# A change to a kernel

A Trainium2 kernel in Tile. Each change is traced through the code before it is run; then its result is given, and at the end why.

## The inputs

From the reference program:

~~~python
D_MODEL = 1024
BATCH = 1
SEQ = 512
DEPTH = 2
GRID_W = 64
CTX_LEN = 256
CHUNK = 64
RMS_EPS = 1e-6
MIX_W = D_MODEL
GLA_W = MIX_W // 4
GLA_HEAD_V = 64
GLA_HEADS = GLA_W // GLA_HEAD_V
GLA_HEAD_K = GLA_HEAD_V // 2
GLA_KDIM = GLA_HEADS * GLA_HEAD_K
GLA_RANK = 16
GLA_GATE_TAU = 16.0
SSD_W = MIX_W // 2
SSD_HEAD_DIM = 64
SSD_HEADS = SSD_W // SSD_HEAD_DIM
SSD_GROUPS = 2
SSD_STATE = 128
SSD_CONV_W = 5
SSD_CONV_CH = SSD_W + 2 * SSD_GROUPS * SSD_STATE
RET_W = MIX_W - GLA_W - SSD_W
RET_HEAD_DIM = 64
RET_HEADS = RET_W // RET_HEAD_DIM
ROPE_BASE = 10000.0
GLA_COLS = 2 * GLA_KDIM + 2 * GLA_W + 2 * GLA_RANK
SSD_COLS = SSD_W + SSD_CONV_CH + 2 * SSD_HEADS
RET_COLS = 4 * RET_W
IN_COLS = GLA_COLS + SSD_COLS + RET_COLS
FFN_HIDDEN = -(-8 * D_MODEL // (3 * 256)) * 256
kernel_name = "hybrid_gla_ssd_retention_dit_block"
_drawn_inputs = setup_inputs
def setup_inputs(seed: int = 0) -> dict:
    key = jax.random.key(seed)
    ks = jax.random.split(key, 24)
    f32 = jnp.float32
    nrm = lambda k, shape, s: jax.random.normal(k, shape, f32) * s
    gain = lambda k, shape: 1.0 + 0.05 * jax.random.normal(k, shape, f32)
    D = D_MODEL
    dt = jnp.exp(jax.random.uniform(ks[17], (DEPTH, 2, SSD_HEADS), f32)
                 * (math.log(0.1) - math.log(0.001)) + math.log(0.001))
    return {
        "x": nrm(ks[0], (BATCH, SEQ, D), 1.0),
        "c": nrm(ks[1], (BATCH, D), 1.0),
        "ctx": nrm(ks[2], (BATCH, CTX_LEN, D), 1.0),
        "c_ctx": nrm(ks[3], (D,), 1.0),
        "ada_w": nrm(ks[4], (DEPTH, D, 6 * D), D ** -0.5),
        "ada_b": nrm(ks[5], (DEPTH, 6 * D), 0.02),
        "norm_mix_pre": gain(ks[6], (DEPTH, D)),
        "norm_mix_post": gain(ks[7], (DEPTH, D)),
        "norm_ffn_pre": gain(ks[8], (DEPTH, D)),
        "norm_ffn_post": gain(ks[9], (DEPTH, D)),
        "w_in": nrm(ks[10], (DEPTH, D, IN_COLS), D ** -0.5),
        "w_out": nrm(ks[11], (DEPTH, MIX_W, D), MIX_W ** -0.5),
        "gla_gate_up": nrm(ks[12], (DEPTH, 2, GLA_RANK, GLA_KDIM), GLA_RANK ** -0.5),
        "gla_gate_b": nrm(ks[13], (DEPTH, 2, GLA_KDIM), 0.1),
        "gla_norm": gain(ks[14], (DEPTH, GLA_W)),
        "ssd_conv_w": nrm(ks[15], (DEPTH, SSD_CONV_W, SSD_CONV_CH), SSD_CONV_W ** -0.5),
        "ssd_conv_b": nrm(ks[16], (DEPTH, SSD_CONV_CH), 0.02),
        "ssd_dt_bias": dt + jnp.log(-jnp.expm1(-dt)),
        "ssd_a_log": jnp.log(jax.random.uniform(ks[18], (DEPTH, 2, SSD_HEADS), f32, 1.0, 16.0)),
        "ssd_d": gain(ks[19], (DEPTH, SSD_HEADS)),
        "ssd_norm": gain(ks[20], (DEPTH, SSD_W)),
        "ret_norm": gain(ks[21], (DEPTH, RET_W)),
        "ffn_w13": nrm(ks[22], (DEPTH, D, 2 * FFN_HIDDEN), D ** -0.5),
        "ffn_w2": nrm(ks[23], (DEPTH, FFN_HIDDEN, D), FFN_HIDDEN ** -0.5),
    }
def setup_inputs(seed=0):
    import zlib
    import numpy as np
    out = dict(_drawn_inputs(seed))
    spreads = {}
    factors = {'gla_gate_b': 2.769,
     'gla_norm': 3.218,
     'ssd_conv_b': 4.548,
     'ssd_d': 8.0,
     'ret_norm': 3.39}
    for name, (base, spread) in spreads.items():
        noise = np.random.default_rng([zlib.crc32(name.encode()), seed]).standard_normal(out[name].shape)
        drawn = base * np.exp(spread * noise) if base else spread * noise
        out[name] = __import__('jax').numpy.asarray(drawn.astype(out[name].dtype))
    for name, factor in factors.items():
        out[name] = (out[name] * factor).astype(out[name].dtype)
    return out
~~~

## The kernel

This version passes the check below. Parts that the changes do not touch are left out, as marked.

~~~python
from contextlib import ExitStack
import numpy as np
import concourse.bacc as bacc
import concourse.bass as bass
import concourse.tile as tile
from concourse import mybir
from concourse._compat import with_exitstack
from concourse.bass_utils import run_bass_kernel_spmd
F32 = mybir.dt.float32
F32R = mybir.dt.float32r
U8 = mybir.dt.uint8
AF = mybir.ActivationFunctionType
ALU = mybir.AluOpType
AX = mybir.AxisListType
PSUM = bass.MemoryType.PSUM
DRAM = bass.MemoryType.DRAM
D = 1024
TL, TC = 512, 256
T = TL + TC
NL = 2
FF = 2816
NF = FF // 128
EPS = 1e-6
LAT = (0, TL)
CTX = (TL, TC)
LEVELS = [64, 32, 16, 8, 4, 2, 1]
C_SSD, C_RET = 800, 2352
def _constants():
# ... lines 29 to 50 left out
    cols = np.tile(np.arange(64), TL // 64).astype(np.float32)
# ... lines 52 to 69 left out
CST, COFF, MSK = _constants()
NC0 = COFF["ident"][1]
@with_exitstack
def tile_backbone(ctx: ExitStack, tc: tile.TileContext, a: dict, out: bass.AP, dbg=None):
    nc = tc.nc
    V, S, G, PE, DMA = nc.vector, nc.scalar, nc.gpsimd, nc.tensor, nc.sync
    dbg = dbg or {}
    pp = ctx.enter_context(tc.tile_pool(name="pp", bufs=1))
    wp = ctx.enter_context(tc.tile_pool(name="wp", bufs=4))
    dp = ctx.enter_context(tc.tile_pool(name="dp", bufs=1, space=DRAM))
    psm = ctx.enter_context(tc.tile_pool(name="psm", bufs=2, space=PSUM))
    psx = ctx.enter_context(tc.tile_pool(name="psx", bufs=5, space=PSUM))
    psa = ctx.enter_context(tc.tile_pool(name="psa", bufs=1, space=PSUM))
    def mm():
        return psm.tile([128, 512], F32, tag="mm", name="mm")
    def px():
        return psx.tile([128, 512], F32, tag="px", name="px")
    def pt(pool, tag, shape, dt=F32, bufs=None):
        kw = {} if bufs is None else {"bufs": bufs}
        return pool.tile(shape, dt, tag=tag, name=tag, **kw)
    def pool(name, bufs=1, side="left"):
        return tc.tile_pool(name=name, bufs=bufs, side=side, reuse_waits="tile")
# ... lines 92 to 99 left out
    def C(k, shape=None, **ax):
        o, n = COFF[k]
        v = cst[0][:, o:o + n] if o < NC0 else cst[1][:, o - NC0:o - NC0 + n]
        return v.rearrange(shape, **ax) if shape else v
# ... lines 104 to 106 left out
    hp = ctx.enter_context(tc.tile_pool(name="hp", bufs=2))
    def hpair():
        t = [pt(hp, "H", [128, 8, T], F32R) for _ in range(2)]
        return t, [h.bitcast(F32) for h in t]
    H = {}
    H["t"], H["f"] = hpair()
    gts = pt(dp, "gts", [NL, 2, 2, D])
    xsd = pt(dp, "xsd", [T, D])
    gds = [pt(dp, f"gd{l}", [16, T]) for l in range(NL)]
    vds = [pt(dp, f"vd{l}", [T, 512]) for l in range(NL)]
    rds = [pt(dp, f"rd{l}", [T, 512]) for l in range(NL)]
    yds = [pt(dp, f"yd{l}", [T, 512]) for l in range(NL)]
    qds = [pt(dp, f"qd{l}", [T, 512]) for l in range(NL)]
    hds = [pt(dp, f"hd{l}", [NF, 128, T if l + 1 < NL else TL]) for l in range(NL)]
    sil = pt(pp, "sil", [128, 8, 32])
    V.memset(sil, 0.0)
    pcs = mm()
    PE.transpose(pcs[:, :16], crow, ident[:16, :16])
    ccol = pt(pp, "ccol", [128, 2, 16])
    V.tensor_copy(ccol[:, 0], pcs[:, :16])
    S.activation(ccol[:, 1], ccol[:, 0], AF.Tanh, scale=0.5)
    V.scalar_tensor_tensor(ccol[:, 1], ccol[:, 1], 1.0, ccol[:, 0], ALU.add, ALU.mult)
    V.tensor_scalar_mul(sil[:, :, 0:2], ccol[:, 1].rearrange("p (r k) -> p k r", r=2), 0.5)
# ... lines 130 to 162 left out
    def ada_load(ap, l, kind, part, nparts, k0, bufs):
        w = 1024 // nparts
        c0 = 1024 * kind + w * part
        raw = pt(ap, "araw", [128, nparts, w], bufs=bufs)
        DMA.dma_start(raw, kblk(a["ada_w"][l, 128 * k0:128 * (k0 + nparts), c0:c0 + w]))
        return raw
    def ada_step(ps, raw, kb, g_w):
        first = None
        for g in range(4):
            args = ps[32 * g:32 * g + 32, :g_w], sil[:, kb, :], raw[:, g_w * g:g_w * g + g_w]
            if first is None:
                first = PE.matmul(*args, start=kb == 0, stop=kb == 7)
            else:
                with tc.high_priority(offset=2000), tc.issue_after(first.ins):
                    PE.matmul(*args, start=kb == 0, stop=kb == 7)
# ... lines 178 to 208 left out
    def ada_half(ap, kind, part):
        ps = px()
        for k0 in range(0, 8, 2):
            raw = ada_load(ap, 0, kind, part, 2, k0, 8)
            for q in range(2):
                ada_step(ps, raw[:, q], k0 + q, 128)
        ada_finish(ap, 0, kind, part, 2, ps, 8)
    NRAW = 3
    class Ada:
        def __init__(self, ap, tasks):
            self.ap = ap
            self.todo = [(l, kind, kb) for l, kind in tasks for kb in range(8)]
            self.raws = []
        def some(self, n):
            for _ in range(min(n, len(self.todo))):
                while len(self.raws) < min(NRAW, len(self.todo)):
                    l, kind, kb = self.todo[len(self.raws)]
                    self.raws.append(ada_load(self.ap, l, kind, 0, 1, kb, NRAW))
                l, kind, kb = self.todo.pop(0)
                if kb == 0:
                    self.ps = psa.tile([128, 512], F32, tag="pa", name="pa")
                ada_step(self.ps, self.raws.pop(0)[:, 0], kb, 256)
                if kb == 7:
                    ada_finish(self.ap, l, kind, 0, 1, self.ps, NRAW)
    def kblk(src):
        return src.rearrange("(k p) n -> p k n", p=128)
    def rstd(np_, src, n, scale, eps):
        t = pt(np_, "rs", [128, 4], bufs=6)[:, :n]
        V.tensor_scalar(t, src, scale, eps, ALU.mult, ALU.add)
        G.tensor_tensor(t, t, half[:, :n], ALU.pow)
        return t
    def mean_sq(np_, pieces):
        ss = pt(np_, "ss", [128, 2], bufs=4)
        o = 0
        sq = pt(np_, "y", [128, D])
# ... lines 244 to 254 left out
    def pre_norm(np_, l, k, tb, x, whole=None, pos=0):
        r = 0 if tb < 4 else 1
        rs = mean_sq(np_, [x])
# ... lines 258 to 280 left out
    def x_tile(np_, xin, bufs=2):
        x = pt(np_, "x", [128, D], bufs=bufs)
        DMA.dma_start(x, xin)
        return x
    def post_norm(np_, pieces, x, gw, dst, cut=False):
        rs = mean_sq(np_, pieces)
# ... lines 287 to 299 left out
    def load_gw(gp, np_, l, w, rs_):
        gw = pt(gp, "gw", [128, 2, D], bufs=1)
        wpt = pt(np_, "xn", [128, D])
        src = a["norm_mix_post"] if w == 0 else a["norm_ffn_post"]
        DMA.dma_start(wpt, src[l:l + 1, :].to_broadcast([128, D]))
        for r in rs_:
            DMA.dma_start(gw[:, r], gts[l, w, r:r + 1, :].to_broadcast([128, D]))
            G.tensor_tensor(gw[:, r], gw[:, r], wpt, ALU.mult)
        return gw
    specs = []
    state = {"next": 0, "units": {}}
    def add(name, shape, srcs, prem=None, hook=None):
        specs.append((name, shape, srcs, prem, hook))
        return len(specs) - 1
    def wtile(hp, tag, shape):
        n = int(np.prod(shape[1:]))
        dims = " ".join(f"d{j}" for j in range(len(shape) - 1))
        kw = {f"d{j}": shape[j + 1] for j in range(len(shape) - 1)}
        dt = F32 if tag == "raw" else F32R
        t = pt(hp, tag, [128, 2048], dt, bufs=1) if tag == "raw" else pt(hp, tag, [128, 1024], dt)
        return t[:, :n].rearrange(f"p ({dims}) -> p {dims}", **kw)
    def split(hp, src, shape, lo_engine):
        hi, lo = wtile(hp, "whi", shape), wtile(hp, "wlo", shape)
        S.copy(hi, src)
        lo_engine.tensor_tensor(lo, src, hi.bitcast(F32), ALU.subtract)
        return hi, lo
# ... lines 326 to 351 left out
    def load13(i, srcs):
        F = state["F"]
        f = srcs["f"]
        raw = wtile(F if f % 2 else wp, "raw", [128, 4, 512])
        def fetch(q):
            DMA.dma_start(raw[:, q:q + 2].rearrange("p s (k n) -> p (s k) n", n=128), srcs[q])
# ... lines 358 to 379 left out
        return {n: tuple(t[q][:, o].rearrange("p (k n) -> p k n", n=128) for q in range(2))
                for n, (t, o) in at.items()}
    def get(i, ahead=1):
        while state["next"] <= min(i + ahead, len(specs) - 1):
            j = state["next"]
            if specs[j][0] == "wo" and j > i:
                break
            load(j)
            state["next"] += 1
        return state["units"].pop(i)
    allsl = slice(None)
    def w_unit(name, src, c0, n, prem=None):
        return add(name, [128, 8, n], [((allsl,), kblk(src[:, c0:c0 + n]))], prem)
    U = [dict() for _ in range(NL)]
    GROUPS = [2, 4, 4, 4, 4, 4]
    for l in range(NL):
        wi = a["w_in"][l]
        u = U[l]
        u["small"] = add("small", [128, 8, 80],
                         [((allsl, allsl, slice(0, 32)), kblk(wi[:, 768:800])),
                          ((allsl, allsl, slice(64, 80)), kblk(wi[:, 2336:2352]))],
                         hook=lambda raw: G.memset(raw[:, :, 32:64], 0.0))
        u["xbc"] = {j: w_unit("xbc", wi, 1312 + 256 * j, 256) for j in (2, 3, 0, 1)}
        u["z"] = [w_unit("z", wi, 800 + 256 * j, 256) for j in range(2)]
        u["gqk"] = w_unit("gqk", wi, 0, 256)
        u["rk"] = w_unit("rk", wi, C_RET + 256, 256)
        u["rq"] = w_unit("rq", wi, C_RET, 256)
        u["rv"] = w_unit("rv", wi, C_RET + 512, 256)
        u["gv"] = w_unit("gv", wi, 256, 256)
        u["gr"] = w_unit("gr", wi, 512, 256)
        u["rg"] = w_unit("rg", wi, C_RET + 768, 256)
        u["wo"] = [w_unit("wo", a["w_out"][l], 256 * j, 256, l) for j in range(4)]
        u["w13"], u["w2"] = {}, {}
        w13 = a["ffn_w13"][l]
        NA = 3 if l + 1 < NL else 4
        u["NA"] = NA
        def add13(f, gate_only, late):
            return add("w13", None, {"f": f, "gate_only": gate_only, "late": late,
                                     0: kblk(w13[:, FF + 128 * f:FF + 128 * f + 128]),
                                     2: kblk(w13[:, 128 * f:128 * f + 128])})
        u["w13a"] = [add13(f, True, False) for f in range(NA)]
        for f in range(NF):
            u["w13"][f] = add13(f, False, f < NA)
        u["passes"] = [(j, range(6 if l + 1 < NL else 4)) for j in range(2)]
        for pi, (j, _) in enumerate(u["passes"]):
            f0 = 0
            for gi, gn in enumerate(GROUPS):
                u["w2"][gi, pi] = add("w2", [128, gn, 512],
                                      [((allsl,), kblk(a["ffn_w2"][l, 128 * f0:128 * (f0 + gn),
                                                                   512 * j:512 * j + 512]))])
                f0 += gn
    def gemm3(ps, lhs, rhs, n):
        hi, lo = lhs
        rh, rl = rhs
        for k in range(n):
            for p, (x, y) in enumerate(((hi, rh), (hi, rl), (lo, rh))):
                PE.matmul(ps, x(k), y(k), start=(k == 0 and p == 0), stop=(k == n - 1 and p == 2))
    def gemm_a(unit, csl, m, seg, cut=False):
        t0, n = seg
        ps = mm()
        w = [(lambda k, t=t: t(k)[:, csl]) for t in unit]
        step = 256 if cut else n
        for o in range(0, n, step):
            h = [(lambda k, t=t: t[:, k, t0 + o:t0 + o + step]) for t in H["t"]]
            gemm3(ps[:m, o:o + step], w, h, 8)
        return ps
    def gemm_b(ps, unit, h, nk=8):
        gemm3(ps, h, unit, nk)
    def at_tb(tb):
        return [(lambda k, t=t: t[:, k, 128 * tb:128 * tb + 128]) for t in H["t"]]
    def heads(ap):
        return ap.rearrange("p d (h e) -> p d h e", e=64)
    def per_head(m, n):
        return m.unsqueeze(1).unsqueeze(3).to_broadcast([128, n, m.shape[1], 64])
    def bc(ap, n):
        return ap.unsqueeze(2).to_broadcast([ap.shape[0], ap.shape[1], n])
    with pool("n0") as n0:
        xa = pt(n0, "xa", [128, 6, D])
        xT = pt(n0, "xT", [128, 8, T])
        def x_first(tb):
            src = a["x"][0] if tb < 4 else a["ctx"][0]
            DMA.dma_start(xa[:, tb], src[128 * (tb % 4):128 * (tb % 4) + 128, :])
        def x_in(tb):
            x = xa[:, tb]
            rs = mean_sq(n0, [x])
            V.tensor_scalar_mul(x, x, rs)
            for j in range(2):
                ps = px()
                for q in range(4):
                    PE.transpose(ps[:, 128 * q:128 * q + 128], x[:, 512 * j + 128 * q:512 * j + 128 * q + 128],
                                 ident)
                dst = xT[:, 4 * j:4 * j + 4, 128 * tb:128 * tb + 128]
                (S.copy if j == 0 else V.tensor_copy)(dst, ps.rearrange("p (k f) -> p k f", f=128))
# ... lines 473 to 493 left out
    for l in range(NL):
# ... lines 495 to 499 left out
        tbs_all = [4, 5, 0, 1, 2, 3]
        tbs_out = [0, 1, 2, 3] if last else tbs_all
# ... lines 502 to 510 left out
        kgf, kgb, rdec, hsel = C("kgf"), C("kgb"), C("rdec"), C("hsel")
        cosc = C("cos", "p (t f) -> p t f", t=4)
        sinc = C("sin", "p (t f) -> p t f", t=4)
        mx = ctx.enter_context(ExitStack())
        Ms = mx.enter_context(pool(f"Ms{l}", side="right"))
        gx = ctx.enter_context(ExitStack())
        M = gx.enter_context(pool(f"M{l}", side="right"))
        gqk = pt(M, "gqk", [128, 2, T])
        GG = pt(M, "GG", [128, 2, T])
        def proj_b(nm, tbs, evac):
            un = get(u[nm])
            for tb in tbs:
                ps = mm()
                gemm_b(ps[:, :256], un, at_tb(tb))
                evac(tb, ps[:, :256])
        with ExitStack() as sx:
            Sp = sx.enter_context(pool(f"S{l}"))
            CB = pt(Sp, "CB", [128, 4, T])
            xs = pt(Sp, "xs", [128, 6, 512])
            dtc = pt(Sp, "dtc", [128, 6, 16])
            gcol = pt(Sp, "gcol", [128, 6, 16])
            eG = pt(Sp, "eG", [128, 6, 16])
            ngc = pt(Sp, "ngc", [128, 6, 8])
            decx = pt(Sp, "decx", [128, 6, 16])
            wcol = pt(Sp, "wcol", [128, 6, 16])
            scx = sx.enter_context(ExitStack())
            Sc = scx.enter_context(pool(f"Sc{l}"))
            with pool(f"Sa{l}") as Sa:
                un = get(u["small"])
                lr = pt(Sa, "lr", [32, T])
                dtx = pt(Sa, "dtx", [80, T])
                dte = pt(Sa, "dte", [80, T])
                R = slice(64, 80)
# ... lines 544 to 613 left out
            with scx:
# ... lines 615 to 619 left out
                for fb in (4, 5, 6, 7, 0, 1, 2, 3):
# ... lines 621 to 630 left out
                    cw = lambda k: cl[:, 16 + 8 * k + fb:17 + 8 * k + fb]
                    S.activation(acc[:, :w], xp[:, 0:w], AF.Identity, bias=cl[:, 56 + fb:57 + fb], scale=cw(0))
                    for k in range(1, 5):
                        V.scalar_tensor_tensor(acc[:, :w], xp[:, k:k + w], cw(k), acc[:, :w],
                                               ALU.mult, ALU.add)
                    th = pt(Sc, "th", [128, T + 4], bufs=2)
                    S.activation(th[:, :w], acc[:, :w], AF.Tanh)
                    dst = CB[:, fb - 4] if fb >= 4 else pt(Sc, "xf", [128, T], bufs=2)
                    for t0, n in segs:
# ... lines 640 to 642 left out
                    if fb < 4:
                        ps = [px(), px()]
                        for tb in range(6):
                            PE.transpose(ps[tb // 4][:, 128 * (tb % 4):128 * (tb % 4) + 128],
                                         dst[:, 128 * tb:128 * tb + 128], ident)
                        fs = slice(128 * fb, 128 * fb + 128)
                        S.copy(xs[:, 0:4, fs], ps[0].rearrange("p (b f) -> p b f", f=128))
                        S.copy(xs[:, 4:6, fs], ps[1][:, :256].rearrange("p (b f) -> p b f", f=128))
            Zp = sx.enter_context(pool(f"Z{l}", side="right"))
            z = pt(Zp, "z", [128, 6, 512])
            for j in range(2):
                un = get(u["z"][j])
                for tb in tbs_out:
                    ps = mm()
                    gemm_b(ps[:, :256], un, at_tb(tb))
                    S.copy(z[:, tb, 256 * j:256 * j + 256], ps[:, :256])
            with pool(f"Sb{l}") as Sb, tc.high_priority(offset=300):
                def ssd_state(tb, d, cur):
                    pst, pstb = px(), px()
                    for g in range(2):
                        PE.transpose(pstb[:, 128 * g:128 * g + 128], CB[:, g, 128 * tb:128 * tb + 128], ident)
                    bt = pt(Sb, "bt", [128, 256], bufs=1)
                    S.copy(bt, pstb[:, :256])
                    xw = pt(Sb, "xw", [128, 512], bufs=2)
                    G.tensor_tensor(xw.rearrange("p (h e) -> p h e", h=8),
                                    xs[:, tb].rearrange("p (h e) -> p h e", h=8),
                                    bc(wcol[:, tb, 8 * d:8 * d + 8], 64), ALU.mult)
                    for g in range(2):
                        PE.matmul(pst[:, 256 * g:256 * g + 256], bt[:, 128 * g:128 * g + 128],
                                  xw[:, 256 * g:256 * g + 256], start=True, stop=True)
                    nst = pt(Sb, "sst" if d == 0 else "sbt", [128, 512], bufs=2 if d == 0 else 4)
                    if cur is None:
                        S.copy(nst, pst)
                    else:
                        G.tensor_tensor(nst.rearrange("p (h e) -> p h e", h=8),
                                        cur.rearrange("p (h e) -> p h e", h=8),
                                        bc(decx[:, tb, 8 * d:8 * d + 8], 64), ALU.mult)
                        V.tensor_tensor(nst, nst, pst, ALU.add)
                    return nst
                def ssd_out(tb, Sf, Sbw):
# ... lines 683 to 687 left out
                    for g in range(2):
                        Rt = pt(Sb, "Rt", [128, 2, 4, 128], bufs=2)
                        for d in range(2):
                            DMA.dma_start(Rt[:, d], gds[l][8 * d + 4 * g:8 * d + 4 * g + 4, tsl]
                                          .unsqueeze(0).to_broadcast([128, 4, 128]))
                        cbm = pt(Sb, "cbm", [128, 2, 128], bufs=2)
                        V.tensor_tensor(cbm, cb[:, 128 * g:128 * g + 128].unsqueeze(1).to_broadcast([128, 2, 128]),
                                        tri, ALU.mult)
                        W = pt(Sb, "W", [128, 4, 128], bufs=2)
                        E = pt(Sb, "E", [128, 4, 128], bufs=2)
                        for h in range(4):
                            hh = 4 * g + h
                            S.activation(E[:, h], Rt[:, 1, h], AF.Identity, bias=ngc[:, tb, hh:hh + 1])
                            V.scalar_tensor_tensor(E[:, h], Rt[:, 0, h], gcol[:, tb, hh:hh + 1],
                                                   E[:, h], ALU.subtract, ALU.min)
                        S.activation(E, E, AF.Exp)
                        for h in range(4):
                            hh = 4 * g + h
                            S.mul(W[:, h], cbm[:, 1], dtc[:, tb, 8 + hh:9 + hh])
                            V.scalar_tensor_tensor(W[:, h], cbm[:, 0], dtc[:, tb, hh:hh + 1],
                                                   W[:, h], ALU.mult, ALU.add)
                        (V if g else G).tensor_tensor(W, W, E, ALU.mult)
                        for h in range(4):
                            hh = 4 * g + h
                            PE.matmul(yi[:, 64 * hh:64 * hh + 64], W[:, h],
                                      xs[:, tb, 64 * hh:64 * hh + 64], start=True, stop=True)
                    y = pt(Sb, "y", [128, 512], bufs=2)
                    yv = y.rearrange("p (h e) -> p h e", h=8)
                    G.tensor_tensor(yv, xs[:, tb].rearrange("p (h e) -> p h e", h=8),
                                    bc(dsk[l], 64), ALU.mult)
                    V.tensor_tensor(y, y, yi, ALU.add)
                    if Sf is not None or Sbw is not None:
                        for d, st in enumerate((Sf, Sbw)):
                            if st is None:
                                continue
                            yx = px()
                            for g in range(2):
                                PE.matmul(yx[:, 256 * g:256 * g + 256], CB[:, 2 + g, tsl],
                                          st[:, 256 * g:256 * g + 256], start=True, stop=True)
                            y1 = pt(Sb, "y1", [128, 512], bufs=2)
                            V.tensor_tensor(y1.rearrange("p (h e) -> p h e", h=8),
                                            yx.rearrange("p (h e) -> p h e", h=8),
                                            bc(eG[:, tb, 8 * d:8 * d + 8], 64), ALU.mult)
                            (V if d else G).tensor_tensor(y, y, y1, ALU.add)
                    tz = pt(Sb, "y1", [128, 512], bufs=2)
                    S.activation(tz, z[:, tb], AF.Tanh, scale=0.5)
                    V.scalar_tensor_tensor(tz, tz, 1.0, z[:, tb], ALU.add, ALU.mult)
                    V.tensor_tensor(z[:, tb], y, tz, ALU.mult)
                    ss = pt(Sb, "ss", [128, 1], bufs=4)
                    S.activation(tz, z[:, tb], AF.Square, accum_out=ss)
                    rs = rstd(Sb, ss, 1, 1.0 / 512, 4 * EPS)
                    V.tensor_scalar_mul(z[:, tb], z[:, tb], rs)
                    DMA.dma_start(yds[l][tsl, :], z[:, tb])
                ada = Ada(adp, [(l, kind) for kind in range(2, 6)] + ([] if last else [(l + 1, 0), (l + 1, 1)]))
                sf = sb = None
                for tbs in ([4, 5], [0, 1, 2, 3]):
                    need = tbs[0] in tbs_out
                    ent = {}
                    for tb in tbs[::-1]:
# ... lines 747 to 749 left out
                    for tb in tbs:
                        if need:
                            ssd_out(tb, sf, ent[tb])
                        if tb != 3:
                            sf = ssd_state(tb, 0, sf)
            un = get(u["gqk"])
            for j in range(2):
                for t0, n in (segs_out if j == 0 else segs_all):
                    ps = gemm_a(un, slice(128 * j, 128 * j + 128), 128, (t0, n))
                    if j == 0:
                        S.mul(gqk[:, j, t0:t0 + n], ps[:, :n], 32.0 ** -0.5)
                    else:
                        S.copy(gqk[:, j, t0:t0 + n], ps[:, :n])
        def to_dram(dr, c0, mode=None):
            def evac(tb, ps):
                sg = pt(Ms, "stg", [128, 256], bufs=2)
                if mode == "center":
                    mu = pt(Ms, "mu", [128, 4], bufs=4)
                    pv = ps.rearrange("p (h e) -> p h e", h=4)
                    V.tensor_reduce(mu, pv, AX.X, ALU.add)
                    V.tensor_scalar_mul(mu, mu, 1.0 / 64)
                    V.tensor_tensor(sg.rearrange("p (h e) -> p h e", h=4), pv, bc(mu, 64), ALU.subtract)
                else:
                    S.copy(sg, ps)
                if mode == "rope" and tb < 4:
                    for j in range(2):
                        v = sg[:, 128 * j:128 * j + 128].rearrange("p (h a f) -> p h a f", h=2, a=2)
                        t = pt(Ms, "rope", [128, 2, 2, 2, 32], bufs=1)
                        for q, cs in enumerate((cosc, sinc)):
                            G.tensor_tensor(t[:, q], v, cs[:, tb].unsqueeze(1).unsqueeze(1)
                                            .to_broadcast([128, 2, 2, 32]), ALU.mult)
                        V.tensor_tensor(v[:, :, 0], t[:, 0, :, 0], t[:, 1, :, 1], ALU.subtract)
                        V.tensor_tensor(v[:, :, 1], t[:, 0, :, 1], t[:, 1, :, 0], ALU.add)
                DMA.dma_start(dr[128 * tb:128 * tb + 128, c0:c0 + 256], sg)
            return evac
        proj_b("rk", tbs_all, to_dram(qds[l], 256, "rope"))
        proj_b("rq", tbs_out, to_dram(qds[l], 0, "rope"))
        ada.some(6)
        proj_b("rv", tbs_all, to_dram(vds[l], 256, "center"))
        ada.some(8)
        rx = ctx.enter_context(ExitStack())
        tok = lambda dr: dr.rearrange("(b p) n -> p b n", p=128)
        M2 = rx.enter_context(pool(f"M2{l}"))
        vvg = pt(M2, "vvg", [128, 6, 512])
        qst = ctx.enter_context(ExitStack())
        Q = qst.enter_context(pool(f"Q{l}", side="right"))
# ... lines 796 to 799 left out
        else:
            DMA.dma_start(qk, tok(qds[l]))
        DMA.dma_start(vvg[:, :, 256:512], tok(vds[l])[:, :, 256:512])
        Rp = qst.enter_context(pool(f"R{l}", side="right"))
        def ret_kv(tb):
            ps = px()
# ... lines 806 to 821 left out
        def ret_step(tb, d, cur):
            st = rkv[tb][:, d]
            if cur is not None:
                for pr in range(2):
                    V.scalar_tensor_tensor(st[:, pr], cur[:, pr], rdec[:, pr:pr + 1], st[:, pr],
                                           ALU.mult, ALU.add)
            return st
        def ret_out(tb, sf, sb):
# ... lines 830 to 840 left out
            A = pt(Rp, "rA", [128, 4, 128], bufs=2)
# ... lines 842 to 896 left out
        def gla_levels(t0, start):
# ... lines 898 to 900 left out
            A = pt(Gp, f"A{t0}", [128, 4, n], bufs=1)
            for li, s in enumerate(LEVELS):
                XX = pt(Gl, "XX", [128, 2, n], bufs=2)
# ... lines 904 to 938 left out
        def gla_kv(tb):
            g, i = (gc, tb - 4) if tb >= 4 else (gl, tb)
            ps = px()
            ds = [d for d in range(2) if tb != (3, 0)[d]]
            for d in ds:
                PE.matmul(ps[:, 256 * d:256 * d + 256], g["kwt"][d][:, 128 * i:128 * i + 128], vvg[:, tb, 0:256],
                          start=True, stop=True)
            kv = pt(Gs, f"gkv{tb}", [128, 2, 256], bufs=1)
            dsl = slice(ds[0], ds[-1] + 1)
            V.tensor_tensor(heads(kv[:, dsl]), heads(ps.rearrange("p (d f) -> p d f", d=2)[:, dsl]),
                            per_head(C("bdg"), len(ds)), ALU.mult)
            return kv
        def gla_step(tb, d, cur):
            g, i = (gc, tb - 4) if tb >= 4 else (gl, tb)
            st = gkv[tb][:, d]
            if cur is not None:
                V.scalar_tensor_tensor(st, cur, g["dec"][d][:, i:i + 1], st, ALU.mult, ALU.add)
            return st
# ... lines 957 to 974 left out
        def ret_gen():
            def st(tb, nxt):
                rkv[tb] = ret_kv(tb)
                if nxt is not None:
                    rb[nxt] = ret_step(tb, 1, rb[tb])
# ... lines 980 to 984 left out
            for tb in (4, 5, 0, 1, 2, 3):
# ... lines 986 to 992 left out
                if tb != 3:
                    rf = ret_step(tb, 0, rf)
                if tb in tbs_out:
                    yield
        ret = ret_gen()
        def pump(n=1):
            for _ in range(n):
                next(ret, None)
# ... lines 1001 to 1005 left out
        gla_levels(0, 2)
        gla_levels(256, 1)
        gls.close()
        pump(100)
        qst.close()
        gx.close()
        proj_b("gv", tbs_all, to_dram(vds[l], 0))
        DMA.dma_start(vvg[:, :, 0:256], tok(vds[l])[:, :, 0:256])
        Gs = gst.enter_context(pool(f"Gs{l}"))
        wop = rx.enter_context(pool(f"wo{l}", bufs=4, side="right"))
        gtp = rx.enter_context(pool(f"gt{l}", bufs=2, side="right"))
        wos = []
        def load_wo():
            j = len(wos)
            load(u["wo"][j], hp=None if j < 2 else wop)
            state["next"] = u["wo"][j] + 1
            wos.append(state["units"].pop(u["wo"][j]))
        fr = {}
        def front_load(tb):
            tsl = slice(128 * tb, 128 * tb + 128)
            gt = pt(gtp, "gt", [128, 512])
            ys = pt(gtp, "ys", [128, 512])
            DMA.dma_start(gt, rds[l][tsl, :])
            DMA.dma_start(ys, yds[l][tsl, :])
            fr[tb] = gt, ys
        gkv, gb = {}, {5: None}
        def gst_(tb, nxt):
            gkv[tb] = gla_kv(tb)
            if nxt is not None:
                gb[nxt] = gla_step(tb, 1, gb[tb])
        gst_(5, 4)
        gst_(4, 3)
        gf = None
        for tb in (4, 5, 0, 1, 2, 3):
            if tb == 0:
                for t in (3, 2, 1, 0):
                    gst_(t, t - 1 if t else None)
            if tb in tbs_out:
                g, i = (gc, tb - 4) if tb >= 4 else (gl, tb)
                gla_out(g, i, tb, gf, gb[tb])
                ada.some(4)
            if tb != 3:
                gf = gla_step(tb, 0, gf)
        proj_b("gr", tbs_out, to_dram(rds[l], 0))
        proj_b("rg", tbs_out, to_dram(rds[l], 256))
        load_wo()
        load_wo()
        front_load(tbs_out[0])
        load_wo()
        front_load(tbs_out[1])
        load_wo()
        ada.some(len(ada.todo) - 12)
        gst.close()
        nps = rx.enter_context(pool(f"nw{l}", bufs=2))
        gw = load_gw(nps, nps, l, 0, [0] if last else [0, 1])
        oT = pt(hp, "H", [128, 3, 2, 8, 128], F32R)
        oTf = oT.bitcast(F32)
        tot = sum(n for _, n in segs_out)
        whole = pt(hp, "H", [128, 8, tot])
        def out_front(pos, tb):
            o = pos % 3
            tsl = slice(128 * tb, 128 * tb + 128)
            if tb not in fr:
                front_load(tb)
            gt, ys = fr[tb]
            S.activation(gt, gt, AF.Silu)
            sq = pt(gtp, "gsq", [128, 512], bufs=1)
            S.activation(sq, vvg[:, tb], AF.Square)
            ss = pt(gtp, "hss", [128, 8], bufs=4)
            V.tensor_reduce(ss, sq.rearrange("p (h e) -> p h e", h=8), AX.X, ALU.add)
            V.tensor_scalar(ss, ss, 1.0 / 64, EPS, ALU.mult, ALU.add)
            G.tensor_tensor(ss, ss, half, ALU.pow)
            G.tensor_tensor(gt, vvg[:, tb], gt, ALU.mult)
            gv8 = gt.rearrange("p (h e) -> p h e", h=8)
            V.tensor_tensor(gv8, gv8, bc(ss, 64), ALU.mult)
            if "ssd" in dbg and l == dbg["l"]:
                DMA.dma_start(dbg["gla"][tsl, :], gt[:, 0:256])
                DMA.dma_start(dbg["ret"][tsl, :], gt[:, 256:512])
                DMA.dma_start(dbg["ssd"][tsl, :], ys)
            srcs = [gt[:, 128 * j:128 * j + 128] for j in range(4)]
            zs = [ys[:, 128 * j:128 * j + 128] for j in range(4)]
            srcs = srcs[:2] + zs + srcs[2:]
            for q0 in (0, 4):
                ps = mm()
                for q in range(4):
                    PE.transpose(ps[:, 128 * q:128 * q + 128], srcs[q0 + q], ident)
                pv = ps.rearrange("p (b f) -> p b f", f=128)
                S.copy(oT[:, o, 0, q0:q0 + 4], pv)
                V.tensor_tensor(oT[:, o, 1, q0:q0 + 4], pv, oTf[:, o, 0, q0:q0 + 4], ALU.subtract)
            po = [px(), px()]
            for j in range(4):
# ... lines 1097 to 1099 left out
        def out_back(pos, tb, po):
            tsl = slice(128 * tb, 128 * tb + 128)
            if l == 0:
                src = (a["x"][0] if tb < 4 else a["ctx"][0])[128 * (tb % 4):128 * (tb % 4) + 128, :]
            else:
                src = xsd[tsl, :]
            x = post_norm(nps, po, x_tile(nps, src), gw[:, 0 if tb < 4 else 1], xsd[tsl, :])
            pre_norm(nps, l, 2, tb, x, whole, pos)
        prev = None
        for pos, tb in enumerate(tbs_out):
# ... lines 1110 to 1121 left out
        NA = u["NA"]
        hview = hds[l].rearrange("f p t -> p f t")
        def hid_load(hr, f, q=None):
            DMA.dma_start(hr, hview[:, f:f + 2])
        def hid_split(hr, hi, lo):
            for q in range(2):
                S.copy(hi[:, q], hr[:, q])
                (G if q else V).tensor_tensor(lo[:, q], hr[:, q], hi[:, q].bitcast(F32), ALU.subtract)
            return hi, lo
        early = {}
        fx = ctx.enter_context(ExitStack())
        HR = fx.enter_context(pool(f"HR{l}", side="right"))
        FB = fx.enter_context(pool(f"FB{l}", side="right"))
        with pool(f"F{l}") as F:
# ... lines 1136 to 1142 left out
            rhs |= {f"t{q + 1}": (thi[:, q], tlo[:, q]) for q in range(4)}
            def rsplit(nm, src, cs, eng):
                hi, lo = (x[:, :, cs] for x in rhs[nm])
                S.copy(hi, src)
                eng.tensor_tensor(lo, src, hi.bitcast(F32), ALU.subtract)
# ... lines 1148 to 1165 left out
            def prod(ps, un, wn, rn, first):
                w, r = un[wn], rhs[rn]
                for k in range(4):
                    for p, (x, y) in enumerate(((0, 0), (0, 1), (1, 0))):
                        PE.matmul(ps[:, :hn], w[x][:, k], r[y][:, k], start=first and k == 0 and p == 0,
                                  stop=k == 3 and p == 2, skip_group_check=True)
            def ut(tag, bufs=2):
                return pt(F, tag, [128, hn], bufs=bufs)
            def up_first(pa, un):
                prod(pa, un, "a11", "b11", True)
                uu = ut("uu", NA + 1)
                S.copy(uu, pa[:, :hn])
                return uu
            def up_gate(pa, un):
                prod(pa, un, "a12", "b21", False)
                g1 = ut("g1", NA + 1)
                S.activation(g1, pa[:, :hn], AF.Silu)
                return g1
# ... lines 1184 to 1228 left out
            def acc_tiles(pi):
                if pi == 0:
                    return [psa.tile([128, 512], F32, tag="pa", name="pa")] + [px() for _ in range(npos - 1)]
                return [mm(), mm()] + [px() for _ in range(npos - 2)]
            def down(ps, hh, un, k0, pos, f):
                lh = [(lambda k, q=q: hh[q][:, k, 128 * pos:128 * pos + 128]) for q in range(2)]
                rh = [(lambda k, t=t: t(k0 + k)) for t in un]
                for k in range(2):
                    for p, (x, y) in enumerate(((0, 0), (0, 1), (1, 0))):
                        PE.matmul(ps, lh[x](k), rh[y](k), start=f + k == 0 and p == 0,
                                  stop=f + k == NF - 1 and p == 2, skip_group_check=True)
# ... lines 1240 to 1249 left out
            def hid_pair(f):
                hr = pt(Dp, "hr", [128, 2, tot], bufs=2)
                hid_load(hr, f)
                return hid_split(hr, *(pt(Dp, t, [128, 2, tot], F32R, bufs=3) for t in ("hidhi", "hidlo")))
# ... lines 1254 to 1262 left out
                def ffn_back(pos, ps):
                    tb = tbs_out[pos]
                    tsl = slice(128 * tb, 128 * tb + 128)
                    dst = out[0, tsl, :] if last else xsd[tsl, :]
                    cut = last and pos == npos - 1
                    x = xs[pos] if last else x_tile(nf, xsd[tsl, :])
                    x = post_norm(nf, [y0[:, pos], ps], x, gw[:, 0 if tb < 4 else 1], dst, cut)
                    if not last:
                        pre_norm(nf, l + 1, 0, tb, x)
# ... lines 1272 to 1302 left out
NAMES = ["x", "c", "ctx", "c_ctx", "ada_w", "ada_b", "norm_mix_pre", "norm_mix_post", "norm_ffn_pre",
         "norm_ffn_post", "w_in", "w_out", "gla_gate_up", "gla_gate_b", "gla_norm", "ssd_conv_w",
         "ssd_conv_b", "ssd_dt_bias", "ssd_a_log", "ssd_d", "ssd_norm", "ret_norm", "ffn_w13", "ffn_w2"]
def kernel(**inputs):
# ... lines 1307 to 1310 left out
    aps = {k: nc.dram_tensor(f"{k}_dram", list(v.shape), mybir.dt.from_np(v.dtype),
                             kind="ExternalInput").ap() for k, v in arrays.items()}
    out = nc.dram_tensor("out_0_dram", [1, TL, D], F32, kind="ExternalOutput").ap()
# ... lines 1314 to 1319 left out
~~~

## The check

Each version is built for the chip and then run in the instruction-level simulator with its race detector on. The run must end, and the outputs must be finite and agree with the reference within bounds. A version can fail by a data race, a semaphore race, a deadlock, NaN or inf, wrong values, a read of memory that it has not written, or a refusal by the build. The simulator fills memory that was never written with NaN and refuses most reads of bytes that still belong to an earlier tile. Tile gives a tile its slot at its first write; tiles of one tag take their slots in the order in which the code first writes them, while other ready work may be reordered; a deadlock over slots is found when the kernel is built.

## Change 1, to the kernel above

~~~diff
--- before.py
+++ after.py
@@ -116,6 +116,7 @@
     vds = [pt(dp, f"vd{l}", [T, 512]) for l in range(NL)]
     rds = [pt(dp, f"rd{l}", [T, 512]) for l in range(NL)]
     yds = [pt(dp, f"yd{l}", [T, 512]) for l in range(NL)]
+    zds = [pt(dp, f"zd{l}", [T, 512]) for l in range(NL)]
     qds = [pt(dp, f"qd{l}", [T, 512]) for l in range(NL)]
     hds = [pt(dp, f"hd{l}", [NF, 128, T if l + 1 < NL else TL]) for l in range(NL)]
     sil = pt(pp, "sil", [128, 8, 32])
@@ -395,19 +396,23 @@
     for l in range(NL):
         wi = a["w_in"][l]
         u = U[l]
+        if l > 0:
+            u["gv"] = w_unit("gv", wi, 256, 256)
         u["small"] = add("small", [128, 8, 80],
                          [((allsl, allsl, slice(0, 32)), kblk(wi[:, 768:800])),
                           ((allsl, allsl, slice(64, 80)), kblk(wi[:, 2336:2352]))],
                          hook=lambda raw: G.memset(raw[:, :, 32:64], 0.0))
         u["xbc"] = {j: w_unit("xbc", wi, 1312 + 256 * j, 256) for j in (2, 3, 0, 1)}
-        u["z"] = [w_unit("z", wi, 800 + 256 * j, 256) for j in range(2)]
         u["gqk"] = w_unit("gqk", wi, 0, 256)
         u["rk"] = w_unit("rk", wi, C_RET + 256, 256)
         u["rq"] = w_unit("rq", wi, C_RET, 256)
         u["rv"] = w_unit("rv", wi, C_RET + 512, 256)
-        u["gv"] = w_unit("gv", wi, 256, 256)
+        if l == 0:
+            u["gv"] = w_unit("gv", wi, 256, 256)
         u["gr"] = w_unit("gr", wi, 512, 256)
         u["rg"] = w_unit("rg", wi, C_RET + 768, 256)
+        for j in range(2):
+            u[f"z{j}"] = w_unit("z", wi, 800 + 256 * j, 256)
         u["wo"] = [w_unit("wo", a["w_out"][l], 256 * j, 256, l) for j in range(4)]
         u["w13"], u["w2"] = {}, {}
         w13 = a["ffn_w13"][l]
@@ -523,6 +528,30 @@
                 ps = mm()
                 gemm_b(ps[:, :256], un, at_tb(tb))
                 evac(tb, ps[:, :256])
+        def to_dram(dr, c0, mode=None):
+            def evac(tb, ps):
+                sg = pt(Ms, "stg", [128, 256], bufs=2)
+                if mode == "center":
+                    mu = pt(Ms, "mu", [128, 4], bufs=4)
+                    pv = ps.rearrange("p (h e) -> p h e", h=4)
+                    V.tensor_reduce(mu, pv, AX.X, ALU.add)
+                    V.tensor_scalar_mul(mu, mu, 1.0 / 64)
+                    V.tensor_tensor(sg.rearrange("p (h e) -> p h e", h=4), pv, bc(mu, 64), ALU.subtract)
+                else:
+                    S.copy(sg, ps)
+                if mode == "rope" and tb < 4:
+                    for j in range(2):
+                        v = sg[:, 128 * j:128 * j + 128].rearrange("p (h a f) -> p h a f", h=2, a=2)
+                        t = pt(Ms, "rope", [128, 2, 2, 2, 32], bufs=1)
+                        for q, cs in enumerate((cosc, sinc)):
+                            G.tensor_tensor(t[:, q], v, cs[:, tb].unsqueeze(1).unsqueeze(1)
+                                            .to_broadcast([128, 2, 2, 32]), ALU.mult)
+                        V.tensor_tensor(v[:, :, 0], t[:, 0, :, 0], t[:, 1, :, 1], ALU.subtract)
+                        V.tensor_tensor(v[:, :, 1], t[:, 0, :, 1], t[:, 1, :, 0], ALU.add)
+                DMA.dma_start(dr[128 * tb:128 * tb + 128, c0:c0 + 256], sg)
+            return evac
+        if l > 0:
+            proj_b("gv", tbs_all, to_dram(vds[l], 0))
         with ExitStack() as sx:
             Sp = sx.enter_context(pool(f"S{l}"))
             CB = pt(Sp, "CB", [128, 4, T])
@@ -648,14 +677,6 @@
                         fs = slice(128 * fb, 128 * fb + 128)
                         S.copy(xs[:, 0:4, fs], ps[0].rearrange("p (b f) -> p b f", f=128))
                         S.copy(xs[:, 4:6, fs], ps[1][:, :256].rearrange("p (b f) -> p b f", f=128))
-            Zp = sx.enter_context(pool(f"Z{l}", side="right"))
-            z = pt(Zp, "z", [128, 6, 512])
-            for j in range(2):
-                un = get(u["z"][j])
-                for tb in tbs_out:
-                    ps = mm()
-                    gemm_b(ps[:, :256], un, at_tb(tb))
-                    S.copy(z[:, tb, 256 * j:256 * j + 256], ps[:, :256])
             with pool(f"Sb{l}") as Sb, tc.high_priority(offset=300):
                 def ssd_state(tb, d, cur):
                     pst, pstb = px(), px()
@@ -711,7 +732,7 @@
                             hh = 4 * g + h
                             PE.matmul(yi[:, 64 * hh:64 * hh + 64], W[:, h],
                                       xs[:, tb, 64 * hh:64 * hh + 64], start=True, stop=True)
-                    y = pt(Sb, "y", [128, 512], bufs=2)
+                    y = pt(Sb, "y", [128, 512], bufs=3)
                     yv = y.rearrange("p (h e) -> p h e", h=8)
                     G.tensor_tensor(yv, xs[:, tb].rearrange("p (h e) -> p h e", h=8),
                                     bc(dsk[l], 64), ALU.mult)
@@ -729,15 +750,7 @@
                                             yx.rearrange("p (h e) -> p h e", h=8),
                                             bc(eG[:, tb, 8 * d:8 * d + 8], 64), ALU.mult)
                             (V if d else G).tensor_tensor(y, y, y1, ALU.add)
-                    tz = pt(Sb, "y1", [128, 512], bufs=2)
-                    S.activation(tz, z[:, tb], AF.Tanh, scale=0.5)
-                    V.scalar_tensor_tensor(tz, tz, 1.0, z[:, tb], ALU.add, ALU.mult)
-                    V.tensor_tensor(z[:, tb], y, tz, ALU.mult)
-                    ss = pt(Sb, "ss", [128, 1], bufs=4)
-                    S.activation(tz, z[:, tb], AF.Square, accum_out=ss)
-                    rs = rstd(Sb, ss, 1, 1.0 / 512, 4 * EPS)
-                    V.tensor_scalar_mul(z[:, tb], z[:, tb], rs)
-                    DMA.dma_start(yds[l][tsl, :], z[:, tb])
+                    DMA.dma_start(yds[l][tsl, :], y)
                 ada = Ada(adp, [(l, kind) for kind in range(2, 6)] + ([] if last else [(l + 1, 0), (l + 1, 1)]))
                 sf = sb = None
                 for tbs in ([4, 5], [0, 1, 2, 3]):
@@ -760,28 +773,6 @@
                         S.mul(gqk[:, j, t0:t0 + n], ps[:, :n], 32.0 ** -0.5)
                     else:
                         S.copy(gqk[:, j, t0:t0 + n], ps[:, :n])
-        def to_dram(dr, c0, mode=None):
-            def evac(tb, ps):
-                sg = pt(Ms, "stg", [128, 256], bufs=2)
-                if mode == "center":
-                    mu = pt(Ms, "mu", [128, 4], bufs=4)
-                    pv = ps.rearrange("p (h e) -> p h e", h=4)
-                    V.tensor_reduce(mu, pv, AX.X, ALU.add)
-                    V.tensor_scalar_mul(mu, mu, 1.0 / 64)
-                    V.tensor_tensor(sg.rearrange("p (h e) -> p h e", h=4), pv, bc(mu, 64), ALU.subtract)
-                else:
-                    S.copy(sg, ps)
-                if mode == "rope" and tb < 4:
-                    for j in range(2):
-                        v = sg[:, 128 * j:128 * j + 128].rearrange("p (h a f) -> p h a f", h=2, a=2)
-                        t = pt(Ms, "rope", [128, 2, 2, 2, 32], bufs=1)
-                        for q, cs in enumerate((cosc, sinc)):
-                            G.tensor_tensor(t[:, q], v, cs[:, tb].unsqueeze(1).unsqueeze(1)
-                                            .to_broadcast([128, 2, 2, 32]), ALU.mult)
-                        V.tensor_tensor(v[:, :, 0], t[:, 0, :, 0], t[:, 1, :, 1], ALU.subtract)
-                        V.tensor_tensor(v[:, :, 1], t[:, 0, :, 1], t[:, 1, :, 0], ALU.add)
-                DMA.dma_start(dr[128 * tb:128 * tb + 128, c0:c0 + 256], sg)
-            return evac
         proj_b("rk", tbs_all, to_dram(qds[l], 256, "rope"))
         proj_b("rq", tbs_out, to_dram(qds[l], 0, "rope"))
         ada.some(6)
@@ -1009,7 +1000,8 @@
         pump(100)
         qst.close()
         gx.close()
-        proj_b("gv", tbs_all, to_dram(vds[l], 0))
+        if l == 0:
+            proj_b("gv", tbs_all, to_dram(vds[l], 0))
         DMA.dma_start(vvg[:, :, 0:256], tok(vds[l])[:, :, 0:256])
         Gs = gst.enter_context(pool(f"Gs{l}"))
         wop = rx.enter_context(pool(f"wo{l}", bufs=4, side="right"))
@@ -1025,8 +1017,8 @@
             tsl = slice(128 * tb, 128 * tb + 128)
             gt = pt(gtp, "gt", [128, 512])
             ys = pt(gtp, "ys", [128, 512])
+            DMA.dma_start(ys, yds[l][tsl, :])
             DMA.dma_start(gt, rds[l][tsl, :])
-            DMA.dma_start(ys, yds[l][tsl, :])
             fr[tb] = gt, ys
         gkv, gb = {}, {5: None}
         def gst_(tb, nxt):
@@ -1048,6 +1040,8 @@
                 gf = gla_step(tb, 0, gf)
         proj_b("gr", tbs_out, to_dram(rds[l], 0))
         proj_b("rg", tbs_out, to_dram(rds[l], 256))
+        for j in range(2):
+            proj_b(f"z{j}", tbs_out, to_dram(zds[l], 256 * j))
         load_wo()
         load_wo()
         front_load(tbs_out[0])
@@ -1068,10 +1062,17 @@
             if tb not in fr:
                 front_load(tb)
             gt, ys = fr[tb]
+            zt = pt(gtp, "zt", [128, 512], bufs=1)
+            DMA.dma_start(zt, zds[l][tsl, :])
             S.activation(gt, gt, AF.Silu)
-            sq = pt(gtp, "gsq", [128, 512], bufs=1)
+            S.activation(zt, zt, AF.Silu)
+            V.tensor_tensor(ys, ys, zt, ALU.mult)
+            sy = pt(Ms, "sy", [128, 1], bufs=4)
+            S.activation(zt, ys, AF.Square, accum_out=sy)
+            S.mul(ys, ys, rstd(Ms, sy, 1, 1.0 / 512, EPS))
+            sq = zt
             S.activation(sq, vvg[:, tb], AF.Square)
-            ss = pt(gtp, "hss", [128, 8], bufs=4)
+            ss = pt(Ms, "hss", [128, 8], bufs=4)
             V.tensor_reduce(ss, sq.rearrange("p (h e) -> p h e", h=8), AX.X, ALU.add)
             V.tensor_scalar(ss, ss, 1.0 / 64, EPS, ALU.mult, ALU.add)
             G.tensor_tensor(ss, ss, half, ALU.pow)
~~~

### Trace

1. The diff, hunk by hunk.
- `zds`: a new DRAM tile `zd{l}` of [768, 512] per layer, its own tag.
- Units: `gv` becomes the first unit of layer 1 and keeps its place in layer 0; the list `u["z"]` becomes `u["z0"]`, `u["z1"]` after `rg`.
- `to_dram` moves above the SSD block; layer 1 runs `proj_b("gv", ...)` there, through tag `stg` of `Ms` into `vds[1][:, 0:256]`.
- The `Z{l}` pool (12 KiB per partition, right side) and the z projection are removed.
- `ssd_out`: `y` goes from 2 to 3 slots; gating and norm are removed; `y` goes straight to `yds`.
- The late `gv` projection now runs only for layer 0.
- `front_load`: the two DMAs change places.
- After `rg`, z0 and z1 go through `to_dram` into `zds`.
- `out_front`: new `zt` (gtp, 1 slot), `sy` and `rs` (Ms); `gsq` becomes an alias of `zt`; `hss` moves to `Ms`.

2. Unit order. `get(i)` loads every spec up to i+1 and pops i, so uses must follow spec order. Layer 0 specs: small, xbc 2, 3, 0, 1, gqk, rk, rq, rv, gv, gr, rg, z0, z1, wo. The printed gets run small, gqk, rk, rq, rv, gv, gr, rg, z0, z1. Layer 1: gv, small, xbc, gqk, rk, rq, rv, gr, rg, z0, z1. The first get is `proj_b("gv", ...)`, then `get(u["small"])`. The two orders agree. `xbc` uses fb 4..7 then 0..3, matching (2, 3, 0, 1), though the get itself is left out.

3. Does prefetch at the new boundaries break? `get(z1)` looks at wo 0 and stops at `if specs[j][0] == "wo" and j > i: break`. `state["next"]` is then wo 0, and `load_wo` loads it and sets next to the following index. This boundary formerly stood behind `rg`. At the layer seam the last w2 of layer 0 prefetches gv instead of small. Its shape [128, 8, 256] is that of any projection unit, so it holds 2048 elements against 1024-element `whi` tiles: two of four slots, if `load` (left out) cuts it in halves. w2 with 4x512 also holds two. Small (640 elements) needs two more, available when the last w2 matmuls finish; those precede it and need nothing from gv. No cycle shows.

4. Is layer 1's early gv projection fed by the right H? It reads `H["t"]` through `at_tb(tb)` for 4, 5, 0, 1, 2, 3. The next code, `get(u["small"])` and its gemm, needs the same H for layer 1, and lines 495 to 510, where setup stands, precede both. gv therefore reads the H that small would read. `to_dram` closes over `Ms`, `cosc`, `sinc`, `bc`, all defined above the new place.

5. Is `vds[1]` read correctly? The columns 0:256 are written at the top and 256:512 by `proj_b("rv", ...)`. Loads `vvg[:, :, 256:512]` and, later, `vvg[:, :, 0:256]` cover the two halves. Each is behind its writers in program order, on one DRAM tile that Tile tracks. All six token blocks are written through `tbs_all`, so no unwritten row is read. In layer 0 the gv line remains in the old position. Closed.

6. `stg` slots. Two slots of [128, 256]; each gv or z trip writes by `S.copy(sg, ps)` and frees when its DMA finishes. For z, layer 0 makes 12 trips and layer 1 makes 8, each needing only an earlier DMA to end. PSUM comes from `mm()` with two banks, freed by the copy. No later instruction is waited for.

7. SSD output. `y` is written by `G.tensor_tensor(yv, ...)`, added to with `yi` on V (a legal PSUM read), then with `y1` on G or V in place. The DMA reads the last version. GpSimd still reads only SBUF operands. The third slot costs 2048 bytes, while the 12 KiB of Z are gone during that phase. The `tz` use of tag `y1` disappears with its whole chain, leaving no reader in the printed lines. The code of `ssd_out` at 683 to 687 is left out; the printed lines use no z there after the change.

8. Is z available when used? `zds[l]` columns 0:256 come from z0, 256:512 from z1, rows for `tbs_out`. `out_front` reads row block tb in `tbs_out`, both halves. In layer 1 rows 512:768 stay unwritten and are never requested, as tb is 0..3. H is still the normal pair: `oT` and `whole`, which take the tag `H` again, are traced after z1. Slot waits then put their first writes behind the z matmuls too. Closed.

9. The arithmetic. Before: (tanh(z/2)+1)·z = 2·silu(z), so y·2silu(z) was divided by sqrt(4m + 4EPS), with m the mean square of y·silu(z). Now y·silu(z) is divided by sqrt(m + EPS): `rstd(Ms, sy, 1, 1.0 / 512, EPS)`. Equal; the factor 2 leaves both places. The Trainium skill's page "ScalarE: Activation LUTs" lists Silu among the functions and says table loads are placed by the compiler; the kernel already used it on `gt`.

10. `zt` by hand, one slot. Trip 0: DMA writes; Silu in place; V multiplies `ys` by it; Square of `ys` overwrites it with `accum_out=sy`; Square of `vvg` overwrites it again; `tensor_reduce` reads. Does the overwrite destroy a needed value? Silu(z) is last read by the V multiply, and `sy` is separate, so no. Trip 1's DMA waits for trip 0's reduce, whose inputs are all earlier. The final trip is the same. Could that waiting DMA block its own release on the SP queue? The reduce needs trip 0's loads, traced before it, and not trip 1's.

11. The row scale. `sy` [128, 1] is written by the accumulator; V forms scale and eps into `rs`; G raises to `half`; `S.mul(ys, ys, rs)` takes a [128, 1] scalar, the form already used with `dtc`. The skill warns in "VectorE: DVE Perf Modes" that a same-engine read after write needs a semaphore; Tile tracks these tile dependencies, and Square to V to G to S crosses engines. The transposes read `ys` slices afterward. Closed.

12. `ys` and `gt` slots. Two each, order inside each tag is unchanged by the exchange. Tag `ys` is now written by V and S after its DMA, but its last readers are still the transposes in the same trip. `yds` is written long before.

13. Is `Ms` still open in `out_front`? `mx.close()` is not printed; `Ms` lies beneath `wop` and `gtp` on the right stack, which `out_front` uses. Closing it beforehand would break the stack order, so it stays. At 32-byte slots the growth is 4·32 for `sy`, 6·32 for `rs`, 4·32 for `hss`: 448 bytes, and `gtp` loses the same `hss`. `zt` replaces `gsq` at equal size. The phase totals cannot be formed from the printed lines.

14. Weighing. No fault follows from any printed line. The riskiest access is the z projection delayed to the end of the mixer, with its DRAM return; `DMA.dma_start(zt, zds[l][tsl, :])` stands after both `proj_b(f"z{j}", ...)` loops and H is not replaced before them. What remains open is 448 bytes of `Ms` in an unseen total and hidden references to the old order. The forecast is a pass.

Verdict before the run: it passes the check (chance of passing: 83 in 100).

### Result

The version passed the check. It also gave the right result on a Trainium2 chip.

## Why change 1 passed

A near version was refused by the build:

~~~text
ValueError: Not enough space for pool "gt0" with 14.4375 kb per partition, max_allocated=0 in MemoryType.SB. There was 12 kb per partition left
  Pool allocated at kernel.py:1008
  line 1316, in kernel: tile_backbone(tc, aps, out)
~~~

From that version to this one:

~~~diff
--- before.py
+++ after.py
@@ -1018,9 +1018,7 @@
             gt = pt(gtp, "gt", [128, 512])
             ys = pt(gtp, "ys", [128, 512])
-            zt = pt(gtp, "zt", [128, 512])
             DMA.dma_start(ys, yds[l][tsl, :])
             DMA.dma_start(gt, rds[l][tsl, :])
-            DMA.dma_start(zt, zds[l][tsl, :])
-            fr[tb] = gt, ys, zt
+            fr[tb] = gt, ys
         gkv, gb = {}, {5: None}
         def gst_(tb, nxt):
@@ -1064,14 +1062,16 @@
             if tb not in fr:
                 front_load(tb)
-            gt, ys, zt = fr[tb]
+            gt, ys = fr[tb]
+            zt = pt(gtp, "zt", [128, 512], bufs=1)
+            DMA.dma_start(zt, zds[l][tsl, :])
             S.activation(gt, gt, AF.Silu)
             S.activation(zt, zt, AF.Silu)
             V.tensor_tensor(ys, ys, zt, ALU.mult)
-            sy = pt(gtp, "sy", [128, 1], bufs=4)
+            sy = pt(Ms, "sy", [128, 1], bufs=4)
             S.activation(zt, ys, AF.Square, accum_out=sy)
-            S.mul(ys, ys, rstd(gtp, sy, 1, 1.0 / 512, EPS))
-            sq = pt(gtp, "gsq", [128, 512], bufs=1)
+            S.mul(ys, ys, rstd(Ms, sy, 1, 1.0 / 512, EPS))
+            sq = zt
             S.activation(sq, vvg[:, tb], AF.Square)
-            ss = pt(gtp, "hss", [128, 8], bufs=4)
+            ss = pt(Ms, "hss", [128, 8], bufs=4)
             V.tensor_reduce(ss, sq.rearrange("p (h e) -> p h e", h=8), AX.X, ALU.add)
             V.tensor_scalar(ss, ss, 1.0 / 64, EPS, ALU.mult, ALU.add)
~~~

The tightest place is space in `gtp`. The change adds `zt`, yet this pool must fit beside `Ms`, `wop` and the rest. In this version `gtp` holds `gt` (2 × 2 KiB), `ys` (2 × 2 KiB) and `zt` (1 × 2 KiB): 10 KiB, because `zt = pt(gtp, "zt", [128, 512], bufs=1)` and `sq = zt` put the gate and the squares into one slot. Reuse is sound: Silu(z) is last read by `V.tensor_tensor(ys, ys, zt, ALU.mult)`, before either Square overwrites it.

The near version took `zt` from the default two slots, kept `gsq`, and held `sy`, `rs` and `hss` there as well: 4 + 4 + 4 + 2 KiB plus 128 + 192 + 128 bytes, exactly the 14.4375 kb of the message, against 12 kb left. Moving the 448 bytes to `Ms` leaves about 11.56 KiB, more than the 10 KiB that `gtp` now takes. The deciding rule, that a pool must fit in what is left, comes from the message; the slot counts come from the code.

The moved order holds too: both z projections and their writes to `zds` stand before `out_front` and before `oT` takes tag `H`.

The trace in hindsight. Step 13 decided it: "`zt` replaces `gsq` at equal size" recounts as 2 KiB for 2 KiB, and 128 + 192 + 128 = 448 bytes enter `Ms` while `gtp` loses 128, a net 320. It left the total open; the message supplies it, and the pass settles that doubt. Step 14 ranked the delayed z projection above space, though the near version failed on space.

Step 10 closed the overwrite of `zt` correctly. Steps 2, 3, 7 and 13 rested partly on left-out lines: the `xbc` get, the halving in `load`, the start of `ssd_out`, and the place of `mx.close()`. The pass settles the unit order and the hidden uses of z for the checked program.

To carry over. When a change adds a work tile to a pool opened late in a phase, multiply each tag by its slot count, the pool default included, and compare the pool before and after. Where one slot serves two uses, check that the first value's last read comes before the overwrite.
